# A change to a kernel

A Trainium2 kernel in raw Bass. Each change is traced through the code before it is run; then its result is given, and at the end why.

## The inputs

From the reference program:

~~~python
D_MODEL = 1024
BATCH = 1
SEQ = 256
DEPTH = 1
DEC_BATCH = 1
DEC_SEQ = 2048
PAST_LEN = 256
GRID_W = 64
GLA_HEADS = 4
GLA_DK = 64
GLA_DV = 128
GLA_LOWRANK = 16
GLA_GATE_NORM = 16.0
GLA_CHUNK = 64
ATT_HEADS = 8
ATT_KV_HEADS = 2
HEAD_DIM = 64
ROPE_AXIS_DIM = HEAD_DIM // 2
ROPE_THETA = 10000.0
Q_BLOCK = 128
D_FF = -(-8 * D_MODEL // (3 * 256)) * 256
N_MOD = 6
EPS = 1e-6
SPLIT_SIZES = (GLA_HEADS * GLA_DK, GLA_HEADS * GLA_DK, GLA_HEADS * GLA_DV, GLA_HEADS * GLA_DV,
               2 * GLA_LOWRANK, ATT_HEADS * HEAD_DIM, ATT_KV_HEADS * HEAD_DIM, ATT_KV_HEADS * HEAD_DIM)
D_IN_PROJ = sum(SPLIT_SIZES)
D_MIX = GLA_HEADS * GLA_DV + ATT_HEADS * HEAD_DIM
kernel_name = 'hybrid_gla_gqa_prefix_dit_step'
F32 = jnp.float32
_drawn_inputs = setup_inputs
def setup_inputs(seed: int = 0) -> dict:
    key = jax.random.key(seed)
    ks = jax.random.split(key, 24)
    nrm = jax.random.normal
    D = D_MODEL
    return {
        'x_prompt': nrm(ks[0], (BATCH, SEQ, D), F32),
        'x_sample': nrm(ks[1], (DEC_BATCH, DEC_SEQ, D), F32),
        'cache_k': nrm(ks[2], (DEC_BATCH, DEPTH, PAST_LEN, ATT_KV_HEADS, HEAD_DIM), F32),
        'cache_v': nrm(ks[3], (DEC_BATCH, DEPTH, PAST_LEN, ATT_KV_HEADS, HEAD_DIM), F32),
        'state_gla_fwd': nrm(ks[4], (DEC_BATCH, DEPTH, GLA_HEADS, GLA_DK, GLA_DV), F32),
        'state_gla_bwd': nrm(ks[5], (DEC_BATCH, DEPTH, GLA_HEADS, GLA_DK, GLA_DV), F32),
        'c': nrm(ks[6], (DEC_BATCH, D), F32),
        'c_ctx': nrm(ks[7], (D,), F32),
        'ada_w': nrm(ks[8], (DEPTH, D, N_MOD * D), F32) * D ** -0.5,
        'ada_b': nrm(ks[9], (DEPTH, N_MOD * D), F32) * 0.02,
        'norm1_g': 1.0 + 0.02 * nrm(ks[10], (DEPTH, D), F32),
        'norm2_g': 1.0 + 0.02 * nrm(ks[11], (DEPTH, D), F32),
        'w_in': nrm(ks[12], (DEPTH, D, D_IN_PROJ), F32) * D ** -0.5,
        'w_gk2': nrm(ks[13], (DEPTH, 2, GLA_LOWRANK, GLA_HEADS * GLA_DK), F32) * GLA_LOWRANK ** -0.5,
        'b_gk2': nrm(ks[14], (DEPTH, 2, GLA_HEADS * GLA_DK), F32) * 0.1,
        'gla_norm_g': 1.0 + 0.02 * nrm(ks[15], (DEPTH, GLA_DV), F32),
        'q_norm_g': 1.0 + 0.02 * nrm(ks[16], (DEPTH, HEAD_DIM), F32),
        'k_norm_g': 1.0 + 0.02 * nrm(ks[17], (DEPTH, HEAD_DIM), F32),
        'w_out': nrm(ks[18], (DEPTH, D_MIX, D), F32) * D_MIX ** -0.5,
        'w_ffn1': nrm(ks[19], (DEPTH, D, D_FF), F32) * D ** -0.5,
        'w_ffn3': nrm(ks[20], (DEPTH, D, D_FF), F32) * D ** -0.5,
        'w_ffn2': nrm(ks[21], (DEPTH, D_FF, D), F32) * D_FF ** -0.5,
        'final_g': 1.0 + 0.02 * nrm(ks[22], (D,), F32),
    }
def setup_inputs(seed=0):
    import zlib
    import numpy as np
    out = dict(_drawn_inputs(seed))
    spreads = {}
    factors = {'cache_k': 8.0,
     'cache_v': 8.0,
     'state_gla_fwd': 42.384,
     'state_gla_bwd': 41.289,
     'norm1_g': 3.301,
     'norm2_g': 12.319,
     'gla_norm_g': 7.974,
     'q_norm_g': 8.0,
     'k_norm_g': 8.142,
     'final_g': 7.956}
    for name, (base, spread) in spreads.items():
        noise = np.random.default_rng([zlib.crc32(name.encode()), seed]).standard_normal(out[name].shape)
        drawn = base * np.exp(spread * noise) if base else spread * noise
        out[name] = __import__('jax').numpy.asarray(drawn.astype(out[name].dtype))
    for name, factor in factors.items():
        out[name] = (out[name] * factor).astype(out[name].dtype)
    return out
~~~

## The kernel

This version passes the check below. Parts that the changes do not touch are left out, as marked.

~~~python
from contextlib import ExitStack
import numpy as np
import concourse.bass as bass
from concourse import mybir
F32 = mybir.dt.float32
F32R = mybir.dt.float32r
U32 = mybir.dt.uint32
ALU = mybir.AluOpType
ACT = mybir.ActivationFunctionType
AX = mybir.AxisListType
P = 128
D_MODEL = 1024
KC = D_MODEL // P
T_LAT = 2048
T_CTX = 256
PAST = 256
N_LAT = T_LAT // P
N_CTX = T_CTX // P
NT = N_LAT + N_CTX
GH = 4
DK = 64
DV = 128
LR = 16
AH = 8
KVH = 2
HD = 64
# ... lines 27 to 31 left out
CH = 64
# ... lines 33 to 37 left out
def wait(eng, sem, value):
    if not (isinstance(value, int) and value <= 0):
        eng.wait_ge(sem, value)
# ... lines 41 to 59 left out
def bc(ap, axis, n):
    a = ap.unsqueeze(axis)
    shape = list(a.shape)
    shape[axis] = n
    return a.to_broadcast(shape)
class Names:
    pass
class Phase:
# ... lines 68 to 72 left out
    def semaphores(self, names):
        new = [self.nc.alloc_semaphore(name=f"{self.name}_{n}") for n in names.split()]
        self.handles += new
        return new
# ... lines 77 to 79 left out
    def sb(self, name, shape, dt=F32):
        return self.stack.enter_context(self.nc.sbuf_tensor(f"{self.name}_{name}", shape, dt))
    def ps(self, name, cols=512):
        return self.stack.enter_context(self.nc.psum_tensor(f"{self.name}_{name}", [P, cols], F32))
def modulation(nc, g):
    NCH = N_MOD * D_MODEL // 512
    with ExitStack() as stack:
        ph = Phase(nc, stack, "mod")
        s = ph.s
        (s.rows, s.w0, s.w1, s.silu, s.tr, s.cT, s.acc, s.bias, s.out, s.back, s.mtr, s.mT, s.done) = ph.semaphores(
# ... lines 90 to 104 left out
        with nc.Block() as block:
            @block.sync
            def _(sp):
                sp.dma_start(g.ident[:, :], g.d_ident).then_inc(s.rows, 16)
                sp.dma_start(crow[0:KC, :], g.c.rearrange("a (k p) -> (a k) p", p=P)).then_inc(s.rows, 16)
                sp.dma_start(crow[KC:2 * KC, :], g.c_ctx.rearrange("(k p) -> k p", p=P)).then_inc(s.rows, 16)
                sp.dma_start(nrow[0:KC, :], g.norm1_g.rearrange("l (k p) -> (l k) p", p=P)).then_inc(s.rows, 16)
                sp.dma_start(nrow[KC:2 * KC, :], g.norm2_g.rearrange("l (k p) -> (l k) p", p=P)).then_inc(s.rows, 16)
                for r in range(2):
                    sp.dma_start(adab[r:r + 1, :], g.ada_b).then_inc(s.rows, 16)
                for n in range(2):
                    sp.dma_start(aw[:, n], ada_w[:, :, n * 512:(n + 1) * 512]).then_inc(s.w[n], 16)
                with sp.Fori(1, NCH // 2) as i:
                    for par in range(2):
                        sp.wait_ge(s.acc, i * 2 + (par - 1))
# ... lines 120 to 125 left out
            def _(act):
                act.wait_ge(s.rows, 16 * 7)
                act.activation(srow[:, :], crow[:, :], ACT.Silu).then_inc(s.silu, 1)
            @block.tensor
            def _(pe):
                pe.wait_ge(s.silu, 1)
                pe.transpose(p_tr[:, 0:2 * KC], srow[:, :], g.ident[0:2 * KC, 0:2 * KC])
                pe.transpose(p_tr[:, 2 * KC:4 * KC], nrow[:, :], g.ident[0:2 * KC, 0:2 * KC]).then_inc(s.tr, 1)
                pe.wait_ge(s.cT, 1)
                def chunk(n, half, par):
# ... lines 136 to 139 left out
                    last.then_inc(s.acc, 1)
# ... lines 141 to 146 left out
                pe.transpose(p_tr[:, 64:64 + 2 * N_MOD * KC], modr[:, :], g.ident[0:96, 0:96]).then_inc(s.mtr, 1)
            @block.vector
            def _(dve):
# ... lines 150 to 153 left out
                with dve.Fori(0, NCH // 2) as i:
                    for par in range(2):
                        dve.wait_ge(s.acc, i * 2 + (par + 1))
                        cols = bass.ds(i * 1024 + par * 512, 512)
                        dve.tensor_tensor(mod[:, cols], p_acc[par][0:2, :], adab[:, cols], ALU.add).then_inc(s.bias, 1)
# ... lines 159 to 166 left out
                last.then_inc(s.done, 1)
                dve.wait_ge(s.done, 1)
class Front:
    def __init__(self, ph, s, g, norm, used):
        self.s, self.g, self.norm, self.used = s, g, norm, used
        (s.x0, s.x1, s.sq, s.ms, s.rstd, s.xn, s.tr, s.hT, s.hi, s.split) = ph.semaphores("x0 x1 sq ms rstd xn tr hT hi split")
# ... lines 173 to 178 left out
        self.hi = ph.sb("hi", [P, 2, KC, P], F32R)
        self.lo = ph.sb("lo", [P, 2, KC, P], F32R)
# ... lines 181 to 191 left out
    def normalise(self, dve, T):
        t, half, par = T
        dve.wait_ge(self.s.sq, t + 1)
        dve.tensor_scalar(self.ms[:, par, :], self.ss[:, par, :], 1.0 / D_MODEL, EPS, ALU.mult, ALU.add).then_inc(self.s.ms, 1)
        dve.wait_ge(self.s.rstd, t + 1)
        dve.tensor_scalar(self.x[:, par, :], self.x[:, par, :], self.rstd[:, par, :], None, ALU.mult).then_inc(self.s.xn, 1)
# ... lines 198 to 201 left out
    def transpose(self, pe, T):
        t, half, par = T
        pe.wait_ge(self.s.xn, t + 1)
        wait(pe, self.s.hT, t)
        for k in range(KC):
            last = pe.transpose(self.p_tr[:, k * P:(k + 1) * P], self.x[:, par, k * P:(k + 1) * P], self.g.ident[:, :])
        last.then_inc(self.s.tr, 1)
# ... lines 209 to 217 left out
    def split(self, dve, T):
# ... lines 219 to 221 left out
        dve.tensor_copy(self.hi[:, par], self.hT[:, :, :]).then_inc(self.s.hi, 1)
        dve.wait_ge(self.s.hi, t + 1)
        dve.tensor_tensor(self.lo[:, par], self.hT[:, :, :], self.hi[:, par].bitcast(F32), ALU.subtract).then_inc(self.s.split, 1)
def load_split_weights(ph, s, w_dram, n_k, cols, w_hi, w_lo, stage):
    (s.w0, s.w1, s.w_hi, s.w_lo) = ph.semaphores("w0 w1 w_hi w_lo")
# ... lines 227 to 230 left out
    def act_part(act):
        for k in range(n_k):
            act.wait_ge([s.w0, s.w1][k % 2], 16 * (k // 2 + 1))
            act.activation(w_hi[:, k, :], stage[:, k % 2, 0:cols], ACT.Copy).then_inc(s.w_hi, 1)
# ... lines 235 to 247 left out
def attention_projection(nc, g):
    NH = AH + KVH
    with ExitStack() as stack:
        ph = Phase(nc, stack, "qkv")
        s = ph.s
        (s.gain, s.gmul, s.rope0, s.rope1, s.mq, s.mkv, s.eq, s.ekv, s.psq, s.ssh, s.msh, s.rsh, s.cs, s.qn, s.m1, s.m2,
         s.rot, s.hq, s.lo_q, s.hk, s.lo_k, s.vhi, s.vlo, s.ptr, s.eptr, s.eptk, s.qout0, s.qout1, s.cache) = ph.semaphores(
# ... lines 255 to 282 left out
        with nc.Block() as block:
            @block.sync
            def _(sp):
# ... lines 286 to 313 left out
                sp.wait_ge(s.cache, 16 * 2 * N_CTX)
            @block.scalar
            def _(act):
                w_act(act)
                def step(U):
# ... lines 319 to 322 left out
                    if T := U.at(3):
# ... lines 324 to 326 left out
                        act.activation(qkv[:, par, 0:NQ], p_q[par][:, :], ACT.Copy).then_inc(s.eq, 1)
                        act.wait_ge(s.mkv, t + 1)
                        act.activation(qkv[:, par, NQ:D_ATT], p_kv[:, 0:D_ATT - NQ], ACT.Copy).then_inc(s.ekv, 1)
# ... lines 330 to 333 left out
                    if T := U.at(4):
# ... lines 335 to 340 left out
                        act.activation(qT[:, par], p_t[:, 0:AH * P].rearrange("p (h q) -> p h q", h=AH), ACT.Copy).then_inc(s.eptr, 1)
                        kt = key_tile(t)
                        col = kt * P
                        act.activation(g.keysT[:, :, :, bass.ds(col, P)],
                                       p_t[:, AH * P:(AH + 4) * P].rearrange("p (g a q) -> p g a q", g=KVH, a=2), ACT.Copy).then_inc(s.eptk, 1)
# ... lines 346 to 348 left out
            def _(dve):
# ... lines 350 to 356 left out
                def step(U):
# ... lines 358 to 361 left out
                    if T := U.at(3):
                        t, hf, par = T
                        dve.wait_ge(s.psq, t + 1)
                        dve.tensor_reduce(ssh[:, :], psq[:, :].rearrange("p (h d) -> p h d", d=HD), AX.X, ALU.add).then_inc(s.ssh, 1)
                        dve.wait_ge(s.ssh, t + 1)
                        dve.tensor_scalar(msh[:, :], ssh[:, :], 1.0 / HD, EPS, ALU.mult, ALU.add).then_inc(s.msh, 1)
# ... lines 368 to 373 left out
                        dve.tensor_tensor(qn[:, :, :], qkv[:, par, 0:NH * HD].rearrange("p (h d) -> p h d", d=HD),
                                          bc(rsh[:, :], 2, HD), ALU.mult).then_inc(s.qn, 1)
# ... lines 376 to 379 left out
                        dve.tensor_tensor(m1[:, :, :], qn[:, :, :], cs[:, 0], ALU.mult).then_inc(s.m1, 1)
                        dve.wait_ge(s.m1, t + 1)
                        dve.wait_ge(s.m2, t + 1)
                        dve.tensor_tensor(rot[:, par], m1[:, :, :], m2[:, :, :], ALU.add).then_inc(s.rot, 1)
# ... lines 384 to 386 left out
                        dve.tensor_copy(khl[:, :, 0:2, :], bc(rot[:, par, AH:NH, :], 2, 2)).then_inc(s.hk, 1)
# ... lines 388 to 393 left out
            def _(pool):
                pool.wait_ge(s.gmul, 1)
                def step(U):
                    if T := U.at(0):
                        fr.root(pool, T)
                    if T := U.at(3):
# ... lines 400 to 404 left out
                        pool.tensor_tensor(cs[:, 1], gain[:, 1], bc(rope[:, par, 1, :], 1, NH), ALU.mult).then_inc(s.cs, 1)
# ... lines 406 to 411 left out
                        for e in range(2):
                            last = pool.tensor_tensor(v5[0][:, :, e, :], v5[1][:, :, 1 - e, :], v5[2][:, :, e, :], ALU.mult)
# ... lines 414 to 416 left out
            def _(pe):
                pe.wait_ge(s.w_lo, KC)
                def step(U):
                    if T := U.at(1):
                        fr.transpose(pe, T)
                    if T := U.at(2):
# ... lines 423 to 425 left out
                        for k in range(KC):
                            last = split_product(pe, p_q[par][:, :], ((fr.hi[:, par, k], fr.lo[:, par, k]),
                                                 (w_hi[:, k, 0:NQ], w_lo[:, k, 0:NQ])), k == 0, k == KC - 1)
                        last.then_inc(s.mq, 1)
                        wait(pe, s.ekv, t)
                        for k in range(KC):
                            last = split_product(pe, p_kv[:, 0:D_ATT - NQ], ((fr.hi[:, par, k], fr.lo[:, par, k]),
                                                 (w_hi[:, k, NQ:D_ATT], w_lo[:, k, NQ:D_ATT])), k == 0, k == KC - 1)
                        last.then_inc(s.mkv, 1)
                    if T := U.at(3):
                        t, hf, par = T
                        pe.wait_ge(s.lo_q, t + 1)
                        pe.wait_ge(s.lo_k, t + 1)
                        wait(pe, s.eptr, t)
                        wait(pe, s.eptk, t)
                        for h in range(AH):
                            pe.transpose(p_t[:, h * P:(h + 1) * P], qhl[:, h].rearrange("p a d -> p (a d)").bitcast(F32), g.ident[:, :])
                        for n in range(4):
                            last = pe.transpose(p_t[:, (AH + n) * P:(AH + n + 1) * P],
                                                khl[:, n // 2, 2 * (n % 2):2 * (n % 2) + 2, :].rearrange("p a d -> p (a d)").bitcast(F32),
                                                g.ident[:, :])
                        last.then_inc(s.ptr, 1)
                steps(pe, 4, step)
def attention(nc, g):
    G4 = AH // KVH
    NKT = (T_LAT + PAST) // P
    NKC = T_CTX // P
    NS = NKT // 2
    ROW = 4 * P
# ... lines 455 to 469 stand in the diff
        ckp = ph.sb("ckp", [P, 2, KVH, 4, HD], F32R)
        qa = ph.sb("qa", [P, 2, ROW], F32R)
        qb = ph.sb("qb", [P, 2, ROW], F32R)
        mx = ph.sb("mx", [P, 2, G4, FULL + 1])
        wm = ph.sb("wm", [P, 2, G4, P], F32R)
# ... lines 475 to 484 stand in the diff
        p_r = [ph.ps("p_r0"), ph.ps("p_r1")]
        p_o = [ph.ps("p_o0"), ph.ps("p_o1")]
        def unit(n, qt, kv):
            u = Names()
            u.n, u.qt, u.kv = n, qt, kv
            if isinstance(n, int) and n >= L_UNITS:
# ... lines 491 to 507 stand in the diff
                    self.ring = [(s.mx, e.p0 + N_PIECES), (s.aux, e.n + 1)]
            def item(self, sem, count):
                bank, before = self.index % 2, self.ring[0]
                self.index += 1
                self.ring = [self.ring[1], (sem, count)]
                return p_r[bank], before
            def pieces(self, v, i0, n):
                return [(v, i, self.item(s.mx, v.p0 + (i + 1))) for i in range(i0, i0 + n)]
# ... lines 516 to 528 stand in the diff
            def unit_steps(self, e, v):
                i0 = 0
                for j in range(e.nds):
                    n = 0
                    if v is not None:
                        n = min(PLAN[j], v.pieces - i0) if e.nds > 1 else v.pieces
                    yield self.step(e, j, v, i0, n, v is not None and j == e.nds - 1)
                    i0 += n
        def schedule(eng, step):
            w = Walk()
            step(w.step(None, 0, of(0), 0, N_PIECES, True))
            for n in range(2):
                for S in w.unit_steps(of(n), of(n + 1)):
                    step(S)
            with eng.Fori(1, N_LAT - 1) as qt:
                e = unit(qt * 2, qt, 0)
                w = Walk(e)
                m = unit(qt * 2 + 1, qt, 1)
                for S in w.unit_steps(e, m):
                    step(S)
                for S in w.unit_steps(m, unit(qt * 2 + 2, qt + 1, 0)):
                    step(S)
            w = Walk(of(L_UNITS - 2))
# ... lines 552 to 558 stand in the diff
            def _(sp):
                for t in range(2):
                    sp.dma_start(ckr[:, t].rearrange("p g d -> p (g d)"), g.cache_k[t * P:(t + 1) * P, :]).then_inc(s.ck, 16)
                    sp.dma_start(cvr[:, t].rearrange("p g d -> p (g d)"), g.cache_v[t * P:(t + 1) * P, :]).then_inc(s.cv, 16)
                def load(v):
                    src = g.qT_tile(v.qt)[:, v.kv * ROW:(v.kv + 1) * ROW]
                    sp.dma_start(qa[:, v.kv, :].bitcast(F32), src).then_inc(s.q[v.kv], 16)
                    sp.dma_start(qb[0:HD, v.kv, :].bitcast(F32), src[0:HD, :]).then_inc(s.q[v.kv], 16)
                def step(S):
                    if S.now is None:
                        if S.turn:
                            load(S.turn[0])
                        return
                    e, j = S.now
                    if j == 0 and not (isinstance(e.n, int) and e.n == U_UNITS - 1):
                        wait(sp, s.st, e.g0)
                        n = e.n + 1
                        load(unit(n, e.qt + e.kv, 1 - e.kv))
                schedule(sp, step)
# ... lines 578 to 583 stand in the diff
                        before = e.a0 + 2 * j - 1
# ... lines 585 to 599 stand in the diff
                for kv in range(KVH):
                    pool.wait_ge(s.out[kv], 16 * NT)
            @block.tensor
            def _(pe):
                pe.wait_ge(s.ckl, 1)
                for t in range(2):
                    for n in range(4):
                        last = pe.transpose(p_s[0][:, (t * 4 + n) * P:(t * 4 + n + 1) * P],
                                            ckp[:, t, n // 2, 2 * (n % 2):2 * (n % 2) + 2, :].rearrange("p a d -> p (a d)").bitcast(F32),
                                            g.ident[:, :])
                last.then_inc(s.ctr, 1)
                pe.wait_ge(s.cte, 2)
                def piece(v, i, item):
                    bank, before = item
                    if i == 0:
                        pe.wait_ge(s.q[v.kv], v.qt * 32 + 32)
                    if before:
                        pe.wait_ge(*before)
                    if v.nds > 1 and i < G4 * FULL:
                        h, c = i // FULL, i % FULL
                        pe.matmul(bank[:, :], qa[:, v.kv, h * P:(h + 1) * P], g.keysT[:, v.kv, 0, c * ROW:(c + 1) * ROW],
                                  start=True, stop=True).then_inc(s.piece, 1)
                    else:
                        h0 = 2 * (i - G4 * FULL if v.nds > 1 else i)
                        k0 = (v.kt0 + 2 * (v.nds - 1)) * P
                        for n in range(2):
                            last = pe.matmul(bank[:, n * 2 * P:(n + 1) * 2 * P], qa[:, v.kv, (h0 + n) * P:(h0 + n + 1) * P],
                                             g.keysT[:, v.kv, 0, k0:k0 + 2 * P], start=True, stop=True)
                        last.then_inc(s.piece, 1)
                def step(S):
                    for v, i, item in S.early:
                        piece(v, i, item)
                    if S.turn:
                        v, (bank, before) = S.turn
                        pe.wait_ge(s.nm, v.n + 1)
                        pe.wait_ge(*before)
                        for h in range(G4):
                            last = pe.transpose(bank[:, h * P:(h + 1) * P], wm[:, v.kv, h, :].bitcast(F32), g.ident[:, :])
                        last.then_inc(s.turn, 1)
                    if S.now:
                        e, j = S.now
                        if j == 0:
                            pe.wait_ge(s.aux, e.n + 1)
                            pe.wait_ge(s.q[e.kv], e.qt * 32 + 32)
                        wait(pe, s.ex, e.g0 + (j - 1))
                        bank = p_s[e.step_no[j] % 2]
                        for i in range(2):
                            kt = slice((e.kt0 + 2 * j + i) * P, (e.kt0 + 2 * j + i + 1) * P)
# ... lines 648 to 658 stand in the diff
                        pe.wait_ge(s.lo, b.g0 + (j + 1))
                        if j == 0:
                            wait(pe, s.osum, b.n - 1)
                        sl = b.step_no[j] % SLOTS_P
                        for i in range(2):
                            v = g.vals[:, (b.kt0 + 2 * j + i) * KVH + b.kv, :]
                            cols = slice(i * ROW, (i + 1) * ROW)
                            pe.matmul(p_o[b.kv][:, :], v, thi[:, sl, cols], start=j == 0 and i == 0, stop=False)
                            last = pe.matmul(p_o[b.kv][:, :], v, tlo[:, sl, cols], start=False, stop=j == b.nds - 1 and i == 1)
                            if i == 1:
                                last.then_inc(s.pv, 1)
                            if pieces:
                                piece(*pieces.pop(0))
                    for p in pieces:
                        piece(*p)
                schedule(pe, step)
            @block.scalar
            def _(act):
                act.wait_ge(s.ctr, 1)
                for t in range(2):
                    act.activation(g.keysT[:, :, :, (N_LAT + t) * P:(N_LAT + t + 1) * P],
                                   p_s[0][:, t * 512:(t + 1) * 512].rearrange("p (g a q) -> p g a q", g=KVH, a=2), ACT.Copy).then_inc(s.cte, 1)
                def step(S):
                    if S.turn:
                        v, (bank, _) = S.turn
# ... lines 684 to 689 stand in the diff
                        act.wait_ge(s.st, e.g0 + (j + 1))
                        wait(act, s.lo, e.g0 + (j - SLOTS_P + 1))
                        if j >= SLOTS_P:
                            act.wait_ge(s.acc, e.a0 + (2 * (j - SLOTS_P) + 1))
                        elif e.nds > 1:
                            wait(act, s.acc, e.a0 + 2 * (j - SLOTS_P + 1))
                        else:
                            act.wait_ge(s.acc, e.a0)
                        act.activation(prob[:, sl, :], p_s[e.step_no[j] % 2][:, :], ACT.Exp).then_inc(s.ex, 1)
# ... lines 699 to 709 stand in the diff
                dve.memset(ones[:, :], 1.0)
                dve.memset(wm[:, :, :, :].bitcast(F32), 0.0).then_inc(s.zero, 1)
                for t in range(2):
                    constant_parts(dve, ckp[:, t])
                dve.wait_ge(s.cv, 32)
                for t in range(2):
                    v_here = g.vals[:, (N_LAT + t) * KVH:(N_LAT + t + 1) * KVH, :]
                    dve.tensor_copy(v_here[:, :, 0:HD], cvr[:, t]).then_inc(s.ckh, 1)
                dve.wait_ge(s.ck, 32)
                for t in range(2):
                    dve.tensor_copy(ckp[:, t, :, 0:2, :], bc(ckr[:, t], 2, 2)).then_inc(s.ckh, 1)
                dve.wait_ge(s.ckh, 4)
                for t in range(2):
                    v_here = g.vals[:, (N_LAT + t) * KVH:(N_LAT + t + 1) * KVH, :]
                    dve.tensor_tensor(v_here[:, :, HD:2 * HD], cvr[:, t], v_here[:, :, 0:HD].bitcast(F32), ALU.subtract)
                    last = dve.tensor_tensor(ckp[:, t, :, 2, :], ckr[:, t], ckp[:, t, :, 0, :].bitcast(F32), ALU.subtract)
                last.then_inc(s.ckl, 1)
                dve.wait_ge(s.zero, 1)
                def piece(v, i, item):
                    bank = item[0]
                    if i == 0:
                        wait(dve, s.nm, v.n - 1)
                    dve.wait_ge(s.piece, v.p0 + (i + 1))
                    if v.nds > 1 and i < G4 * FULL:
                        h, c = i // FULL, i % FULL
                        dve.tensor_reduce(mx[:, v.kv, h, c:c + 1], bank[:, :], AX.X, ALU.max).then_inc(s.mx, 1)
                    else:
                        h0 = 2 * (i - G4 * FULL if v.nds > 1 else i)
                        dve.tensor_reduce(mx[:, v.kv, h0:h0 + 2, FULL], bank[:, :].rearrange("p (h k) -> p h k", h=2), AX.X, ALU.max).then_inc(s.mx, 1)
                    if i == v.pieces - 1:
                        dve.wait_ge(s.mx, v.p0 + v.pieces)
                        wait(dve, s.turn, v.n - 1)
                        parts = mx[:, v.kv, :, :] if v.nds > 1 else mx[:, v.kv, :, FULL:FULL + 1]
                        dve.tensor_reduce(wm[:, v.kv, :, HD], parts, AX.X, ALU.max).then_inc(s.nm, 1)
                def step(S):
                    for p in S.early:
                        piece(*p)
                    if S.low:
                        b, j = S.low
# ... lines 749 to 756 stand in the diff
                        sv = osb[:, :].rearrange("p (n e q) -> p n e q", e=2, q=P)
# ... lines 758 to 778 stand in the diff
def gla_projection(nc, g):
    NB = 4
    BW = D_GLA // NB
    with ExitStack() as stack:
        ph = Phase(nc, stack, "gp")
        s = ph.s
        (s.b0, s.b1, s.b2, s.b3, s.e0, s.e1, s.e2, s.e3, s.o0, s.o1) = ph.semaphores(
            "b0 b1 b2 b3 e0 e1 e2 e3 o0 o1")
        b, e, o = [s.b0, s.b1, s.b2, s.b3], [s.e0, s.e1, s.e2, s.e3], [s.o0, s.o1]
        fr = Front(ph, s, g, 0, b[NB - 1])
        w_hi = ph.sb("w_hi", [P, KC, D_GLA], F32R)
        w_lo = ph.sb("w_lo", [P, KC, D_GLA], F32R)
        stage = ph.sb("stage", [P, 2, D_GLA])
        out = ph.sb("out", [P, 2, D_GLA])
        p_b = [ph.ps(f"p_b{j}") for j in range(NB)]
        w_sp, w_act, w_dve = load_split_weights(ph, s, g.w_in[0, :, 0:D_GLA], KC, D_GLA, w_hi, w_lo, stage)
        def evacuate(eng, copy, T, banks):
            t, hf, par = T
            for j in banks:
                eng.wait_ge(b[j], t + 1)
                if not (isinstance(t, int) and t < 2):
                    eng.wait_ge(o[par], hf * 16)
                copy(out[:, par, j * BW:(j + 1) * BW], p_b[j][:, 0:BW]).then_inc(e[j], 1)
        with nc.Block() as block:
            @block.sync
            def _(sp):
                w_sp(sp)
                def step(U):
                    if T := U.at(3):
                        t, hf, par = T
# ... lines 809 to 863 left out
def gla_states(nc, g):
    NG = 2 * GH * DK
    with ExitStack() as stack:
        ph = Phase(nc, stack, "gs")
        s = ph.s
        (s.const, s.wgz, s.in0, s.in1, s.v0, s.v1, s.lrp, s.lrT, s.gk, s.ab, s.ex1, s.ln, s.mn, s.gate, s.cum, s.dec,
         s.e1, s.e2, s.e3, s.edec, s.qs, s.qt, s.kt, s.ke, s.tq, s.tk, s.u, s.etq, s.etk, s.scan, s.ub, s.out0, s.out1,
         s.init, s.z, s.back, s.fin) = ph.semaphores(
# ... lines 872 to 887 left out
        qt = ph.sb("qt", [P, GH, 2, DK])
# ... lines 889 to 900 left out
        with nc.Block() as block:
            @block.sync
            def _(sp):
# ... lines 904 to 929 left out
                sp.wait_ge(s.out0, 16 * (NT // 2))
                sp.wait_ge(s.out1, 16 * (NT // 2))
                sp.wait_ge(s.back, 1)
                for n, (out, idx) in enumerate(((g.new_f, slot_of(T_CTX // CH, True)), (g.new_b, slot_of(-1, True)))):
                    sp.dma_start(out.rearrange("h k v -> k h v"), g.states[n * DK:(n + 1) * DK, idx]).then_inc(s.fin, 16)
                sp.wait_ge(s.fin, 32)
            @block.gpsimd
            def _(pool):
                pool.memset(wg[:, :, :, :], 0.0).then_inc(s.wgz, 1)
                def step(U):
                    if T := U.at(2):
# ... lines 941 to 943 left out
                        pool.tensor_tensor(ke[:, :, :, :], bc(qk[:, par, GH * DK:V0].rearrange("p (h d) -> p h d", h=GH), 2, 2),
                                           e3[:, :, :, :], ALU.mult).then_inc(s.ke, 1)
                steps(pool, 4, step)
            @block.tensor
            def _(pe):
                pe.wait_ge(s.const, 16 * 6)
                def step(U):
                    if T := U.at(1):
# ... lines 952 to 955 left out
                        pe.transpose(p_a[0:2 * LR, 0:P], lr[:, par, :], g.ident[:, :]).then_inc(s.lrp, 1)
# ... lines 957 to 974 left out
                    if T := U.at(3):
                        t, hf, par = T
                        pe.wait_ge(s.qt, t + 1)
# ... lines 978 to 990 left out
                        for c in range(2):
                            rows = slice(c * CH, (c + 1) * CH)
# ... lines 993 to 998 left out
            def _(act):
                def step(U):
# ... lines 1001 to 1021 left out
                    if T := U.at(3):
# ... lines 1023 to 1026 left out
                        act.activation(qkT[:, par, :, 0, :], p_q[:, :].rearrange("p (h q) -> p h q", h=GH), ACT.Copy).then_inc(s.etq, 1)
                        act.wait_ge(s.tk, t + 1)
                        act.activation(qkT[:, par, :, 1, :], p_k[:, :].rearrange("p (h q) -> p h q", h=GH), ACT.Copy).then_inc(s.etk, 1)
# ... lines 1030 to 1040 left out
            def _(dve):
# ... lines 1042 to 1047 left out
                def step(U):
# ... lines 1049 to 1053 left out
                    if T := U.at(2):
                        t, hf, par = T
                        dve.tensor_scalar(qs[:, :, :], qk[:, par, 0:GH * DK].rearrange("p (h d) -> p h d", h=GH), DK ** -0.5, None,
                                          ALU.mult).then_inc(s.qs, 1)
# ... lines 1058 to 1060 left out
                        dve.tensor_tensor(qt[:, :, :, :], bc(qs[:, :, :], 2, 2), e1[:, :, :, :], ALU.mult).then_inc(s.qt, 1)
                        dve.wait_ge(s.e2, t + 1)
                        wait(dve, s.tk, t)
                        dve.tensor_tensor(kt[:, :, :, :], bc(qk[:, par, GH * DK:V0].rearrange("p (h d) -> p h d", h=GH), 2, 2),
                                          e2[:, :, :, :], ALU.mult).then_inc(s.kt, 1)
# ... lines 1066 to 1071 left out
                    if T := U.at(3):
# ... lines 1073 to 1077 left out
                        for c in range(2):
# ... lines 1079 to 1082 left out
                            for h in range(GH):
                                idx = slot_of(chunk + c, ctx)
                                state = lambda i: g.states[0:DK, bass.ds(i, 1), h, :].rearrange("p o v -> p (o v)")
                                dve.scalar_tensor_tensor(state(idx + 1), state(idx), g.decay[0:DK, h, bass.ds(2 * t + c, 1)],
                                                         p_u[c][0:DK, h * DV:(h + 1) * DV], ALU.mult, ALU.add).then_inc(s.scan, 1)
# ... lines 1088 to 1108 left out
def gla_outputs(nc, g):
    with ExitStack() as stack:
        ph = Phase(nc, stack, "go")
        s = ph.s
        (s.const, s.z0, s.qk0, s.qk1, s.vo0, s.vo1, s.af, s.abk, s.mf, s.mb, s.o, s.sq, s.ss, s.ms, s.rs, s.on, s.sg,
         s.gg, s.mix, s.tr, s.et, s.st0, s.st1) = ph.semaphores(
            "const z0 qk0 qk1 vo0 vo1 af abk mf mb o sq ss ms rs on sg gg mix tr et st0 st1")
        s.qk, s.vo, s.st = [s.qk0, s.qk1], [s.vo0, s.vo1], [s.st0, s.st1]
# ... lines 1117 to 1134 left out
        p_o = [ph.ps("p_o0"), ph.ps("p_o1")]
        p_m = ph.ps("p_m")
        V0 = 2 * GH * DK
        with nc.Block() as block:
            @block.sync
            def _(sp):
# ... lines 1141 to 1143 left out
                def step(U):
                    if T := U.at(3):
                        t, hf, par = T
                        sp.wait_ge(s.et, t + 1)
                        sp.dma_start(g.mix_tile(t)[:, 0:GH * P], mT[:, par, :]).then_inc(s.st[par], 16)
# ... lines 1149 to 1158 left out
                for par in range(2):
                    sp.wait_ge(s.st[par], 16 * (NT // 2))
            @block.gpsimd
            def _(pool):
                pool.wait_ge(s.const, 32)
                def step(U):
                    if T := U.at(1):
# ... lines 1166 to 1168 left out
                        pool.tensor_tensor(gg[:, :, :], sg[:, :, :], bc(gg_[:, :], 1, GH), ALU.mult).then_inc(s.gg, 1)
# ... lines 1170 to 1173 left out
            def _(pe):
                def step(U):
                    if T := U.at(1):
# ... lines 1177 to 1179 left out
                        for r, (bank, done, free) in enumerate(((p_f, s.af, s.mf), (p_b, s.abk, s.mb))):
                            wait(pe, free, t)
                            rows = slice(r * DK, (r + 1) * DK)
                            for h in range(GH):
                                last = pe.matmul(bank[:, h * P:(h + 1) * P], kT[rows, par, h, :], qp[rows, par, h, 0:4:3, :], start=True, stop=True)
                            last.then_inc(done, 1)
# ... lines 1186 to 1210 left out
            def _(act):
                def step(U):
                    if T := U.at(1):
# ... lines 1214 to 1219 left out
                        act.activation(sq[:, :, :].rearrange("p h v -> p (h v)"), p_o[par][:, :], ACT.Square).then_inc(s.sq, 1)
                    if T := U.at(2):
                        t, hf, par = T
                        act.wait_ge(s.tr, t + 1)
                        if not (isinstance(t, int) and t < 2):
                            act.wait_ge(s.st[par], hf * 16)
                        act.activation(mT[:, par, :], p_m[:, :], ACT.Copy).then_inc(s.et, 1)
                steps(act, 3, step)
            @block.vector
            def _(dve):
                dve.memset(qp[:, :, :, 1:3, :], 0.0).then_inc(s.z0, 1)
                dve.wait_ge(s.const, 32)
                def step(U):
                    if T := U.at(1):
                        t, hf, par = T
                        for r, (bank, done, to, got) in enumerate(((p_f, s.mf, af, s.af), (p_b, s.mb, ab, s.abk))):
                            dve.wait_ge(got, t + 1)
                            wait(dve, s.o, t - 1)
                            dve.tensor_tensor(to[:, par].bitcast(U32), bank[:, :].rearrange("p (h q) -> p h q", h=GH).bitcast(U32),
                                              bc(mask[:, r, :], 1, GH), ALU.bitwise_and).then_inc(done, 1)
                        dve.wait_ge(s.sq, t + 1)
                        dve.tensor_reduce(ss[:, :], sq[:, :, :], AX.X, ALU.add).then_inc(s.ss, 1)
                        dve.wait_ge(s.ss, t + 1)
                        dve.tensor_scalar(ms[:, :], ss[:, :], 1.0 / DV, EPS, ALU.mult, ALU.add).then_inc(s.ms, 1)
                        dve.wait_ge(s.rs, t + 1)
                        dve.tensor_tensor(on[:, :, :], p_o[par][:, :].rearrange("p (h v) -> p h v", h=GH), bc(rs[:, :], 2, DV),
                                          ALU.mult).then_inc(s.on, 1)
# ... lines 1247 to 1249 left out
                        dve.tensor_tensor(mix[:, :, :], on[:, :, :], gg[:, :, :], ALU.mult).then_inc(s.mix, 1)
                steps(dve, 3, step)
def output_projection(nc, g):
    with ExitStack() as stack:
        ph = Phase(nc, stack, "op")
        s = ph.s
        (s.gates, s.m0, s.m1, s.x0, s.x1, s.mhi, s.mlo, s.y0, s.y1, s.g0, s.g1, s.r, s.xs0, s.xs1, s.sq, s.ms, s.rstd,
         s.xn, s.tr, s.hT, s.hs0, s.hs1) = ph.semaphores(
# ... lines 1258 to 1278 left out
        with nc.Block() as block:
# ... lines 1280 to 1335 left out
            def _(act):
                w_act(act)
                def step(U):
                    if T := U.at(0):
# ... lines 1340 to 1342 left out
                        act.activation(mhi[:, par], m[:, par], ACT.Copy).then_inc(s.mhi, 1)
# ... lines 1344 to 1360 left out
            def _(dve):
                w_dve(dve)
                dve.wait_ge(s.gates, 32)
                def step(U):
# ... lines 1365 to 1368 left out
                    if T := U.at(2):
                        t, hf, par = T
                        c = cond_of(t)
                        for n in range(2):
                            dve.wait_ge(s.y[n], t + 1)
                            cols = slice(n * 512, (n + 1) * 512)
                            dve.tensor_tensor(y[:, cols], p_y[par][n][:, :], gate[:, c, cols], ALU.mult).then_inc(s.gt[n], 1)
# ... lines 1376 to 1380 left out
                        dve.tensor_tensor(x1[:, par, :], y[:, :], x[:, par, :], ALU.add).then_inc(s.r, 1)
                        dve.wait_ge(s.sq, t + 1)
                        dve.tensor_scalar(ms[:, :], ss[:, :], 1.0 / D_MODEL, EPS, ALU.mult, ALU.add).then_inc(s.ms, 1)
                        dve.wait_ge(s.rstd, t + 1)
                        wait(dve, s.tr, t)
                        dve.tensor_scalar(xn[:, :], x1[:, par, :], rstd[:, :], None, ALU.mult).then_inc(s.xn, 1)
                steps(dve, 4, step)
def feed_forward(nc, g):
    BT = 512
    BTT = BT // P
# ... lines 1391 to 1395 left out
    with ExitStack() as stack:
        ph = Phase(nc, stack, "ff")
        s = ph.s
        (s.w0, s.w1, s.w_hi, s.w_lo, s.h0, s.h1, s.h_hi, s.h_lo, s.fing, s.x, s.a, s.used, s.silu, s.mul, s.ghi, s.glo,
         s.y, s.gt, s.res, s.sq, s.ms, s.rs, s.fin, s.out) = ph.semaphores(
# ... lines 1401 to 1418 left out
        bank = [ph.ps(f"p{j}") for j in range(8)]
# ... lines 1420 to 1440 left out
        with nc.Block() as block:
            @block.sync
            def _(sp):
# ... lines 1444 to 1448 left out
                def body(b):
                    def up(f, par, item, pair):
                        wait(sp, s.w_lo, item - 1)
# ... lines 1452 to 1454 left out
                    def down(i, n, k0, k1, par, item, pair):
                        wait(sp, s.w_lo, item - 1)
# ... lines 1457 to 1562 left out
            def _(dve):
# ... lines 1564 to 1568 left out
                def residual(b, n):
                    nt = width(b) // P
                    cols = slice(n * HN, (n + 1) * HN)
                    for t in range(nt):
                        done = b * (2 * BTT) + (n * nt + t)
# ... lines 1574 to 1581 left out
                def final_norm(b):
                    for t in range(width(b) // P):
                        done = b * BTT + t
# ... lines 1585 to 1588 left out
                def gated(b, f, par):
# ... lines 1590 to 1594 left out
                    hi = ghi[:, bass.ds(f, 1), 0:bt].rearrange("p o q -> p (o q)")
                    lo = glo[:, bass.ds(f, 1), 0:bt].rearrange("p o q -> p (o q)")
# ... lines 1597 to 1625 left out
def hybrid_block(nc, a, outs, consts):
    with ExitStack() as top:
# ... lines 1628 to 1665 left out
        g.ident = top.enter_context(nc.sbuf_tensor("ident", [P, P], F32))
# ... lines 1667 to 1685 left out
def _constants():
# ... lines 1687 to 1692 left out
    inv = (np.float32(10000.0) ** (-np.arange(0, 2 * half, 2, dtype=np.float32) / np.float32(2 * half))).astype(np.float32)
# ... lines 1694 to 1723 left out
~~~

## The check

Each version is built for the chip and then run in the instruction-level simulator with its race detector on. The run must end, and the outputs must be finite and agree with the reference within bounds. A version can fail by a data race, a semaphore race, a deadlock, NaN or inf, wrong values, a read of memory that it has not written, or a refusal by the build. The simulator fills memory that was never written with NaN and refuses most reads of bytes that still belong to an earlier tile.

## Change 1, to the kernel above

~~~diff
--- before.py
+++ after.py
@@ -455,15 +455,15 @@
     SLOTS_P = 6
     FULL = T_LAT // ROW
     N_PIECES = G4 * FULL + G4 // 2
-    PLAN = [0, 2, 2, 3, 3, 3, 3, 2, 0]
+    PLAN = [1, 2, 2, 3, 2, 3, 3, 2, 0]
     L_UNITS = 2 * N_LAT
     U_UNITS = 2 * NT
     with ExitStack() as stack:
         ph = Phase(nc, stack, "att")
         s = ph.s
         (s.zero, s.ck, s.cv, s.ckh, s.ckl, s.ctr, s.cte, s.q0, s.q1, s.piece, s.mx, s.nm, s.turn, s.aux, s.st, s.ex, s.hi, s.lo,
-         s.pv, s.acc, s.ls, s.inv, s.osb, s.osum, s.oo, s.out0, s.out1) = ph.semaphores(
-            "zero ck cv ckh ckl ctr cte q0 q1 piece mx nm turn aux st ex hi lo pv acc ls inv osb osum oo out0 out1")
+         s.pv, s.acc, s.ls, s.rec, s.lb, s.tsums, s.osb, s.osum, s.oo, s.out0, s.out1) = ph.semaphores(
+            "zero ck cv ckh ckl ctr cte q0 q1 piece mx nm turn aux st ex hi lo pv acc ls rec lb tsums osb osum oo out0 out1")
         s.q, s.out = [s.q0, s.q1], [s.out0, s.out1]
         ckr = ph.sb("ckr", [P, 2, KVH, HD])
         cvr = ph.sb("cvr", [P, 2, KVH, HD])
@@ -475,10 +475,11 @@
         prob = ph.sb("prob", [P, SLOTS_P, 2 * ROW])
         thi = ph.sb("thi", [P, SLOTS_P, 2 * ROW], F32R)
         tlo = ph.sb("tlo", [P, SLOTS_P, 2 * ROW], F32R)
-        acc = ph.sb("acc", [P, 2, ROW])
-        ones = ph.sb("ones", [P, P])
-        inv = ph.sb("inv", [P, 2, P])
+        acc = ph.sb("acc", [P, 2 + KVH * N_CTX, ROW])
+        ones = ph.sb("ones", [P, 1])
         osb = ph.sb("osb", [HD, ROW])
+        rec = ph.sb("rec", [P, G4])
+        lb = ph.sb("lb", [P, G4, HD])
         osum = ph.sb("osum", [P, 2, P])
         oo = ph.sb("oo", [P, 2, 2 * P])
         p_s = [ph.ps("p_s0", 2 * ROW), ph.ps("p_s1", 2 * ROW)]
@@ -491,17 +492,18 @@
                 m = n - L_UNITS
                 u.nds, u.kt0, u.pieces = NKC // 2, NKT, G4 // 2
                 u.g0, u.p0, u.a0 = L_UNITS * NS + m, L_UNITS * N_PIECES + m * u.pieces, L_UNITS * (2 * NS - 1) + m
-                u.step_no = [L_UNITS * NS + m]
+                u.step_no, u.sums = [L_UNITS * NS + m], 2 + m
             else:
                 u.nds, u.kt0, u.pieces = NS, 0, N_PIECES
                 u.g0, u.p0, u.a0 = n * NS, n * N_PIECES, n * (2 * NS - 1)
+                u.sums = kv
                 u.step_no = [kv * NS + j for j in range(NS)]
             return u
         def of(n):
             return unit(n, n // 2, n % 2)
         class Walk:
             def __init__(self, e=None):
-                self.index, self.fin, self.out, self.done, self.ring = 1, None, None, [None, None, None], [None, None]
+                self.index, self.fin, self.out, self.store, self.done, self.ring = 1, None, None, None, [None, None, None], [None, None]
                 if e is not None:
                     b = unit(e.n - 1, e.qt - 1, 1)
                     self.index, self.done = 0, [(b, NS - 3), (b, NS - 2), (b, NS - 1)]
@@ -516,13 +518,15 @@
             def step(self, e, j, v, i0, n, turn):
                 S = Names()
                 S.now = (e, j) if e is not None else None
-                S.low, S.val, S.fin, S.out = self.done[1], self.done[0], None, self.out
+                S.low, S.val, S.fin = self.done[1], self.done[0], None
                 S.early = self.pieces(v, i0, n) if n and (e is None or e.nds == 1) else []
                 S.turn = (v, self.item(s.aux, v.n + 1)) if turn else None
+                S.turn_sums = (self.out, self.item(s.oo, self.out.n + 1)) if self.out is not None else None
                 if self.fin is not None:
-                    S.fin = (self.fin, self.item(s.inv, self.fin.n + 1))
+                    S.fin = (self.fin, self.item(s.rec, self.fin.n + 1))
                 S.max = self.pieces(v, i0, n) if n and not S.early else []
-                self.out = self.fin
+                S.store = self.store
+                self.store, self.out = self.out, self.fin
                 self.fin = S.val[0] if S.val is not None and S.val[1] == S.val[0].nds - 1 else None
                 self.done = [self.done[1], self.done[2], S.now]
                 return S
@@ -552,7 +556,7 @@
             for n in range(L_UNITS - 2, U_UNITS):
                 for S in w.unit_steps(of(n), of(n + 1) if n + 1 < U_UNITS else None):
                     step(S)
-            for _ in range(5):
+            for _ in range(6):
                 step(w.step(None, 0, None, 0, 0, False))
         with nc.Block() as block:
             @block.sync
@@ -578,6 +582,11 @@
             @block.gpsimd
             def _(pool):
                 def step(S):
+                    if S.fin:
+                        b = S.fin[0]
+                        pool.wait_ge(s.rec, b.n + 1)
+                        wait(pool, s.tsums, b.n)
+                        pool.tensor_copy(lb[:, :, :], bc(rec[:, :], 2, HD)).then_inc(s.lb, 1)
                     if S.now:
                         e, j = S.now
                         sl = e.step_no[j] % SLOTS_P
@@ -585,15 +594,16 @@
                         pool.wait_ge(s.ex, e.g0 + (j + 1))
                         a, b = prob[:, sl, 0:ROW], prob[:, sl, ROW:2 * ROW]
                         if j == 0:
-                            wait(pool, s.ls, e.n - 1)
-                            pool.tensor_tensor(acc[:, e.kv, :], a, b, ALU.add).then_inc(s.acc, 1)
+                            if e.nds > 1:
+                                wait(pool, s.ls, e.n - 1)
+                            pool.tensor_tensor(acc[:, e.sums, :], a, b, ALU.add).then_inc(s.acc, 1)
                         else:
                             pool.wait_ge(s.acc, before)
-                            pool.tensor_tensor(acc[:, e.kv, :], acc[:, e.kv, :], a, ALU.add).then_inc(s.acc, 1)
+                            pool.tensor_tensor(acc[:, e.sums, :], acc[:, e.sums, :], a, ALU.add).then_inc(s.acc, 1)
                             pool.wait_ge(s.acc, before + 1)
-                            pool.tensor_tensor(acc[:, e.kv, :], acc[:, e.kv, :], b, ALU.add).then_inc(s.acc, 1)
-                    if S.out:
-                        b = S.out
+                            pool.tensor_tensor(acc[:, e.sums, :], acc[:, e.sums, :], b, ALU.add).then_inc(s.acc, 1)
+                    if S.store:
+                        b = S.store
                         pool.wait_ge(s.oo, b.n + 1)
                         pool.dma_start(g.mix_tile(b.qt)[:, (4 + 2 * b.kv) * P:(6 + 2 * b.kv) * P], oo[:, b.kv, :]).then_inc(s.out[b.kv], 16)
                 schedule(pool, step)
@@ -648,11 +658,20 @@
                             pe.matmul(bank[:, i * ROW:(i + 1) * ROW], g.keysT[:, e.kv, 0, kt], qa[:, e.kv, :], start=True, stop=False)
                             last = pe.matmul(bank[:, i * ROW:(i + 1) * ROW], g.keysT[:, e.kv, 1, kt], qb[:, e.kv, :], start=False, stop=True)
                         last.then_inc(s.st, 1)
+                    if S.turn_sums:
+                        b, (bank, before) = S.turn_sums
+                        pe.wait_ge(s.lb, b.n + 1)
+                        pe.wait_ge(*before)
+                        for n in range(2):
+                            last = pe.transpose(bank[:, n * P:(n + 1) * P], lb[:, 2 * n:2 * n + 2, :].rearrange("p h d -> p (h d)"), g.ident[:, :])
+                        last.then_inc(s.tsums, 1)
                     if S.fin:
                         b, (bank, before) = S.fin
                         pe.wait_ge(s.acc, b.a0 + (2 * b.nds - 1))
                         pe.wait_ge(*before)
-                        pe.matmul(bank[:, :], ones[:, :], acc[:, b.kv, :], start=True, stop=True).then_inc(s.ls, 1)
+                        for h in range(G4):
+                            last = pe.matmul(bank[:, h:h + 1], acc[:, b.sums, h * P:(h + 1) * P], ones[:, 0:1], start=True, stop=True)
+                        last.then_inc(s.ls, 1)
                     pieces = list(S.max)
                     if S.val:
                         b, j = S.val
@@ -684,6 +703,11 @@
                         act.wait_ge(s.turn, v.n + 1)
                         wait(act, s.st, v.g0 - (NS if v.nds > 1 else 1))
                         act.activation(qb[HD:P, v.kv, :], bank[HD:P, :], ACT.Copy).then_inc(s.aux, 1)
+                    if S.fin:
+                        b = S.fin[0]
+                        act.wait_ge(s.pv, b.g0 + b.nds)
+                        wait(act, s.osum, b.n)
+                        act.activation(osb[:, :], p_o[b.kv][HD:P, :], ACT.Copy).then_inc(s.osb, 1)
                     if S.now:
                         e, j = S.now
                         sl = e.step_no[j] % SLOTS_P
@@ -699,11 +723,6 @@
                         act.wait_ge(s.ex, e.g0 + (j + 1))
                         wait(act, s.pv, e.g0 + (j - SLOTS_P + 1))
                         act.activation(thi[:, sl, :], prob[:, sl, :], ACT.Copy).then_inc(s.hi, 1)
-                    if S.fin:
-                        b = S.fin[0]
-                        act.wait_ge(s.pv, b.g0 + b.nds)
-                        wait(act, s.osum, b.n)
-                        act.activation(osb[:, :], p_o[b.kv][HD:P, :], ACT.Copy).then_inc(s.osb, 1)
                 schedule(act, step)
             @block.vector
             def _(dve):
@@ -749,8 +768,15 @@
                         sl = b.step_no[j] % SLOTS_P
                         dve.wait_ge(s.hi, b.g0 + (j + 1))
                         dve.tensor_tensor(tlo[:, sl, :], prob[:, sl, :], thi[:, sl, :].bitcast(F32), ALU.subtract).then_inc(s.lo, 1)
-                    if S.out:
-                        b = S.out
+                    if S.turn_sums:
+                        b, (bank, _) = S.turn_sums
+                        dve.wait_ge(s.osum, b.n + 1)
+                        dve.wait_ge(s.tsums, b.n + 1)
+                        if not (isinstance(b.qt, int) and b.qt == 0):
+                            dve.wait_ge(s.out[b.kv], b.qt * 16)
+                        dve.tensor_tensor(oo[:, b.kv, :], osum[:, :, :].rearrange("p n q -> p (n q)"), bank[:, 0:2 * P], ALU.mult).then_inc(s.oo, 1)
+                    if S.fin:
+                        b, (bank, _) = S.fin
                         dve.wait_ge(s.osb, b.n + 1)
                         wait(dve, s.oo, b.n)
                         ov = p_o[b.kv][0:HD, :].rearrange("p (n e q) -> p n e q", e=2, q=P)
@@ -758,21 +784,9 @@
                         for e in range(2):
                             last = dve.tensor_tensor(osum[e * HD:(e + 1) * HD, :, :], ov[:, :, e, :], sv[:, :, e, :], ALU.add)
                         last.then_inc(s.osum, 1)
-                        dve.wait_ge(s.osum, b.n + 1)
-                        dve.wait_ge(s.inv, b.n + 1)
-                        if not (isinstance(b.qt, int) and b.qt == 0):
-                            dve.wait_ge(s.out[b.kv], b.qt * 16)
-                        dve.tensor_tensor(oo[:, b.kv, :], osum[:, :, :].rearrange("p n q -> p (n q)"),
-                                          inv[:, :, :].rearrange("p n q -> p (n q)"), ALU.mult).then_inc(s.oo, 1)
-                    if S.fin:
-                        b, (bank, _) = S.fin
                         dve.wait_ge(s.ls, b.n + 1)
-                        wait(dve, s.oo, b.n)
-                        lv = bank[:, :].rearrange("p (n e q) -> p n e q", e=2, q=P)
-                        for e in range(2):
-                            rows = slice(e * HD, (e + 1) * HD)
-                            last = dve.reciprocal(inv[rows, :, :], lv[rows, :, e, :])
-                        last.then_inc(s.inv, 1)
+                        wait(dve, s.lb, b.n)
+                        dve.reciprocal(rec[:, :], bank[:, 0:G4]).then_inc(s.rec, 1)
                     for p in S.max:
                         piece(*p)
                 schedule(dve, step)
~~~

### Trace

1. Hunks in order.
 - `PLAN` goes from [0,2,2,3,3,3,3,2,0] to [1,2,2,3,2,3,3,2,0].
 - Semaphore `inv` goes; `rec`, `lb`, `tsums` arrive.
 - `acc` grows from 2 to `2 + KVH*N_CTX` rows, `ones` shrinks to [P,1], `inv` goes, and `rec` [P,4] and `lb` [P,4,64] arrive.
 - `unit` gains `sums`. `Walk` gains `store` and an extra ring item `turn_sums`. The tail has 6 steps.
 - Pool: new copy `rec`→`lb`, `acc` indexed by `e.sums`, store one step later.
 - PE: `turn_sums` transposes, and `fin` becomes four N=1 matmuls.
 - ScalarE: the `osb` copy moves ahead of `S.now`.
 - VectorE: the `oo` product moves to `turn_sums`; `osum` and the reciprocal sit in `fin`.

2. Pieces. The new `PLAN` sums to 1+2+2+3+2+3+3+2+0 = 18 = `N_PIECES` (4*4+2). For v = unit 32 (`pieces` 2), j=0 gives min(1,2)=1, j=1 gives min(2,1)=1, then 0. All pieces are issued before the turn at j=8.

3. Is a piece at j=0 too early for its inputs? PE waits `s.q[v.kv], v.qt*32+32`. SP issues that load at j=0 after `wait(sp, s.st, e.g0)`, which the preceding unit's scores satisfy, so PE blocks on nothing of its own. The old readers of `qa[v.kv]` are the pieces and scores of unit v.n-2, ahead of that `st` count. On VectorE, `wait(dve, s.nm, v.n - 1)` covers reuse of `mx[:, v.kv]`. The load is ordered both ways.

4. Does the ring keep the two `p_r` banks straight, with 21 items per unit instead of 20? `Walk()` starts at index 1. The first step takes 18 pieces + turn, giving index 20. Unit 0 takes 19, giving 39. Unit 1 takes 18 + turn + fin + turn_sums = 21, giving 60. The loop's `Walk(e)` starts at 0: same parity. The last two items are piece 58 (bank 0) and turn 59 (bank 1), matching `ring = [(s.mx, e.p0 + N_PIECES), (s.aux, e.n + 1)]`. A trip takes 42 items, even, so every trip and the closing `Walk(of(30))` start on bank 0 with the same pending pair.

5. Do the loop's carried fields match? Unit 0's step j=8 becomes `S.val` three steps later (unit 1, j=2), `fin` at j=3, `turn_sums` at j=4, `store` at j=5. At a unit boundary `fin`, `out` and `store` are therefore None, as in the fresh `Walk(e)`. PE takes items in the order turn, turn_sums, fin, max, as the Walk does, and VectorE takes turn_sums, fin, max in that order.

6. Tail. Let unit 31's j=8 be T; units 32 to 35 run at T+1 to T+4. Unit 31: fin at T+4, turn_sums T+5. Unit 35: val T+7, fin T+8, turn_sums T+9, store T+10. Six tail steps cover T+5 to T+10, so each `s.out` reaches 16*18.

7. `acc` rows. Context m=0..3 uses rows 2..5, and the allocation has 2+2*2=6. Unit 33 adds at T+2, before unit 31's sums are read at T+4, but in row 3 rather than row 1, so dropping the `s.ls` wait for `nds == 1` leaves no reuse. Latent units still wait `s.ls, e.n-1`, which covers unit e.n-2 of the same kv. PE's `fin` waits `b.a0 + (2*nds-1)`: 17 adds for nine steps, 1 for a context unit; both match pool's increments.

8. Hazards on the small buffers.
 - `rec`: VectorE writes after `wait(dve, s.lb, b.n)`; pool reads after `s.rec, b.n+1`.
 - `lb`: pool writes after `s.tsums, b.n`; PE reads after `s.lb, b.n+1`.
 - `osum`: written after `s.oo, b.n`, read after `s.osum, b.n+1`.
 - `osb`: ScalarE writes after `s.osum, b.n`; VectorE reads after `s.osb, b.n+1`.
 - `oo[b.kv]`: rewritten after `s.out[b.kv] >= b.qt*16`, all earlier stores of that kv, and stored after `s.oo, b.n+1`.
 - `p_o[kv]`: PE's first product waits `s.osum, b.n-1`, covering unit b.n-2; that count follows `osb`, so both readers are done. ScalarE and VectorE reads of the bank are separated by `s.osb`.

9. Bank reuse in `p_r`: the item two after fin waits `s.rec`, two after turn_sums waits `s.oo`. Both increments sit on the VectorE instruction that reads the bank. The Trainium skill's PSUM page makes any two engines on one bank and quadrant a collision, so these waits matter; they are present through `pe.wait_ge(*before)`.

10. Could the new circle rec→lb→tsums→oo block? Latent case, j=3: PE computes `ls` after its scores. ScalarE's `osb` needs `pv` from PE's j=2. VectorE then makes `osum` and `rec`; a later piece of PE's j=3 waits `rec`, already obtainable. Pool copies `lb` at j=3 before its add. PE at j=4 waits `lb`, then VectorE makes `oo`. No backward edge.

11. Context case, the tight one, T+5: PE turns unit 31 (needs `lb` from pool's T+4), then sums unit 32. VectorE consumes turn 31, then fin 32 (`osb` needs `pv` from PE's T+4). Pool's T+5 waits `rec` 33 and `tsums` 32, both already reachable. PE's product for unit 33 waits `osum` 32, made at T+4. At T+4 ScalarE's exp waits `acc, e.a0`, from pool's T+3, which waits no T+4 event. The store waited for by `s.out` at T+7 (unit 33) is unit 31's, issued at T+6 from `oo` made at T+5. It closes.

12. ScalarE's moved copy: it waits `pv, b.g0+b.nds`, raised by PE one step earlier, and PE's scores there need only the exp of the step before that. Moving it ahead of `S.now` adds no cycle.

13. Values. `fin` gives bank[q,h] = Σ acc[key, h*128+q], four single matmuls with `start=True` in disjoint columns. By the PSUM page a start clears bits, not data, so columns 0..2 survive. `lb[q,h,:]` = 1/l. Its transpose n has row e*64+d, column q, value 1/l for head 2n+e. `osum` row (e,d), slot n holds head 2n+e. They agree.

14. Operands. The transpose is fp32 into fp32 PSUM with a 128x128 `g.ident`. Pool touches SBUF only. The `oo` product has one PSUM input. The reciprocal reads PSUM and writes SBUF. `ones` is memset before the VectorE work that raises `ckl`, and PE waits `ckl`. `lb` is fully written before its first read. PSUM stays 4+2+2=8 banks.

15. Space: `acc` +8192, `ones` -508, `inv` -1024, `lb` +1024, `rec` +16, about +7700 bytes. Printed phase buffers come to about 111 KB; `keysT` and `vals`, by their indices, add about 61 KB. The other persistent allocations are left out, so no exact total forms, but some 35 KB remain under the 208 KiB usable.

16. Weighing. No fault appeared in parity, drain length, hazards, layout or operand rules. The riskiest new access is the PE write of the transposed reciprocals into a shared `p_r` bank in the context tail, closed by `pe.wait_ge(*before)` with the parity of step 4. The residual doubt is the unseen SBUF total. The forecast is a pass.

Verdict before the run: it passes the check (chance of passing: 88 in 100).

### Result

The version passed the check.

## Why change 1 passed

A near version deadlocked:

~~~text
DeadlockException: Deadlock detected!
simulate(): machine quiescent with 5 timeline(s) still parked — deadlock:
  The program has branches, so an instruction said to be still to come may never run.
  Core 0: PL is stuck at I-4998 (UnconditionalBranch, just after kernel.py:608): att_out1 (Sem128) is 272 and must be >= 288. Everything found on this core that adds to it has run; PL I-2570 (DMACopy, kernel.py:608) is the last in program order.
[cut]
~~~

From that version to this one:

~~~diff
--- before.py
+++ after.py
@@ -476,5 +476,5 @@
         thi = ph.sb("thi", [P, SLOTS_P, 2 * ROW], F32R)
         tlo = ph.sb("tlo", [P, SLOTS_P, 2 * ROW], F32R)
-        acc = ph.sb("acc", [P, 2 + 2 * KVH * N_CTX // 2, ROW])
+        acc = ph.sb("acc", [P, 2 + KVH * N_CTX, ROW])
         ones = ph.sb("ones", [P, 1])
         osb = ph.sb("osb", [HD, ROW])
@@ -557,5 +557,5 @@
                 for S in w.unit_steps(of(n), of(n + 1) if n + 1 < U_UNITS else None):
                     step(S)
-            for _ in range(5):
+            for _ in range(6):
                 step(w.step(None, 0, None, 0, 0, False))
         with nc.Block() as block:
~~~

The easiest place to break is the end of the pipeline. The change puts one more stage between `fin` and the store: `self.store, self.out = self.out, self.fin`. Let unit 31's last step be T. Units 32 to 35 run at T+1 to T+4; unit 35 reaches `S.val` at T+7, `S.fin` at T+8, `S.turn_sums` at T+9 and `S.store` at T+10. The tail begins at T+5, so six steps are needed, and `for _ in range(6):` supplies them.

The near version kept `range(5)`, so it stopped at T+9. Unit 35, the last with kv 1, got its product but no `dma_start` on Pool. Seventeen stores give 17 * 16 = 272, while `pool.wait_ge(s.out[kv], 16 * NT)` asks 16 * 18 = 288. The message says exactly that: `att_out1` is 272 and must be >= 288, with every found adder already run. The deciding rule comes from the code: each unit's store must be emitted before the final wait counts it.

The older range(5) was enough because the store then followed `fin` by one step, at T+9. Bank reuse in `p_r` is held by `pe.wait_ge(*before)`, and each loop trip takes 42 items, an even number, so the parity returns.

On a chip. No chip run of this version is shown, and a pass in the simulator leaves that open.

The trace in hindsight. The forecast was right. Step 6 decided it, counting unit 35's store at T+10 and all 18 increments.

Step 12 is false in "need only the exp of the step before that": `wait(pe, s.ex, e.g0 + (j - 1))` asks for the exp two steps earlier, a weaker demand, so no cycle follows.

Step 15 is false in "some 35 KB remain": about 212,800 - 110,772 - 61,440 leaves about 40,600 bytes before `ident` (512 bytes, printed) and the left-out allocations. That step rested on left-out lines, and the passing build settles its doubt about SBUF space.

To carry over. When a change adds a stage to a software pipeline whose tail is a fixed number of empty steps, count the step at which the last unit reaches its final stage, and compare the increments made by then with the closing wait.
